# A change to a kernel

A Trainium2 kernel in raw Bass. Each change is traced through the code before it is run; then its result is given, and at the end why.

## The inputs

From the reference program:

~~~python
D_MODEL = 1024
BATCH = 1
SEQ = 512
DEPTH = 2
ATT_HEADS = 8
ATT_KV_GROUPS = 2
ATT_HPG = ATT_HEADS // ATT_KV_GROUPS
HEAD_DIM = 64
D_ATT = ATT_HEADS * HEAD_DIM
D_KV = ATT_KV_GROUPS * HEAD_DIM
N_BRANCH = 3
CMP_LEN = 32
CMP_STRIDE = 16
CMP_HIDDEN = 256
SLC_BLOCK = 64
SLC_TOPN = 16
WINDOW = 512
Q_BLOCK = 128
SEL_FORCE = 1.0e4
REL_BUCKETS = 32
REL_MAX_DIST = 128
GMLP_GROUPS = 4
GMLP_GROUP_DIM = 64
D_GMLP = GMLP_GROUPS * GMLP_GROUP_DIM
GMLP_CHUNK = 128
SSM_HEADS = 4
SSM_HEAD_DIM = 64
D_SSM = SSM_HEADS * SSM_HEAD_DIM
SSM_GROUPS = 2
SSM_STATE = 128
SSM_CONV = 4
SSM_CHUNK = 256
D_XBC = D_SSM + 2 * SSM_GROUPS * SSM_STATE
D_MIX = D_ATT + D_GMLP + D_SSM
D_ATT_IN = D_ATT + 6 * D_KV + ATT_HEADS * N_BRANCH
D_GMLP_IN = 2 * D_GMLP
D_SSM_IN = D_SSM + D_XBC + SSM_HEADS
D_IN = D_ATT_IN + D_GMLP_IN + D_SSM_IN
D_FF = 2816
N_SUB = 3
ALPHA = (2 * DEPTH) ** 0.25
BETA = (8 * DEPTH) ** -0.25
LN_EPS = 1e-5
_first_inputs = first_inputs
D_MIX_2 = D_MODEL
def setup_inputs(seed=0):
    out = dict(first_inputs(seed))
    for name, value in second_inputs(seed + 1).items():
        if name != "x":
            out[name + "_2"] = value
    return out
def setup_inputs(seed=0):
    import zlib
    import numpy as np
    out = dict(_drawn_inputs(seed))
    spreads = {}
    factors = {'dn_norm_g_2': 5.558, 'sc_norm_g_2': 3.063, 'norm2_g_2': 2.956, 'final_norm_g_2': 2.863}
    for name, (base, spread) in spreads.items():
        noise = np.random.default_rng([zlib.crc32(name.encode()), seed]).standard_normal(out[name].shape)
        drawn = base * np.exp(spread * noise) if base else spread * noise
        out[name] = __import__('jax').numpy.asarray(drawn.astype(out[name].dtype))
    for name, factor in factors.items():
        out[name] = (out[name] * factor).astype(out[name].dtype)
    return out
~~~

## The kernel

This version passes the check below. Parts that the changes do not touch are left out, as marked.

~~~python
import math
from collections import namedtuple
from contextlib import ExitStack, contextmanager
import numpy as np
import concourse.bass as bass
from concourse import mybir
F32 = mybir.dt.float32
F32R = mybir.dt.float32r
ALU = mybir.AluOpType
ACT = mybir.ActivationFunctionType
AX = mybir.AxisListType
P = 128
T = 512
TT = T // P
D = 1024
DT = D // P
# ... lines 17 to 22 left out
HEADS, GROUPS, HD = 8, 2, 64
HPG = HEADS // GROUPS
# ... lines 25 to 36 left out
D_SSM, SH, SG, NSTATE, SCONV = 256, 4, 2, 128, 4
# ... lines 38 to 44 left out
DH, DHD, DCONV = 4, 128, 4
DW = DH * DHD
SCW, SCCONV = 512, 3
SCT = SCW // P
# ... lines 49 to 100 left out
    return nc.inline_tensor(np.ascontiguousarray(value, np.float32), name=name).ap()
# ... lines 102 to 106 left out
def product(pe, out, stationary, moving, first, last):
# ... lines 108 to 111 left out
def low_part(dve, low, value, high):
    return dve.tensor_tensor(low, value, high.bitcast(F32), ALU.subtract)
def chain(engine, sem):
    done = [0]
    def link(instruction):
        done[0] += 1
        instruction.then_inc(sem, 1)
        engine.wait_ge(sem, done[0])
        return instruction
    return link
def setup(nc, M, I, ahead, hid):
    order = [2, 0, 3, 1]
    with stage(nc, "setup", "consts tri_landed onehot x_landed rel_landed mask_row turned copied tape_ready tape_copied "
# ... lines 125 to 130 left out
        ada, part = sb("ada_chunks", 4, DT, T), sb("ada_part", 2, T)
# ... lines 132 to 270 left out
ADA_K, ADA_PARTS = 2, 3
class Ada:
    def __init__(self, M, I, columns, finished):
        self.columns, self.finished = columns, finished
        self.M, self.I, self.pieces = M, I, len(columns) * (DT // ADA_K)
# ... lines 276 to 280 left out
    def sum(self, dve, S, n):
        chunk, k = n // (DT // ADA_K), ADA_K * (n % (DT // ADA_K))
        part = self.part[:, chunk % ADA_PARTS, :]
# ... lines 284 to 302 left out
        for part, l, s in self.finished:
# ... lines 304 to 307 left out
        M = self.M
        link = chain(dve, S.mod_chain)
        dve.wait_ge(S.ada_column, len(self.columns))
        for part, l, s, at in self.places()[0]:
# ... lines 312 to 338 left out
        for part, l, s, at in self.places()[0]:
# ... lines 340 to 361 left out
class Down:
    SLOTS = 4
    def __init__(self, nc, memory, tag, M, I, boundary, w_down, raw, rows_high, rows_low, following, gate=None, gate_there=False, extra=0):
        sb = tensors(nc, memory, tag + "_")
        self.following, self.gate_there, self.extra = following, gate_there, extra
        self.nc, self.M, self.I, self.boundary = nc, M, I, boundary
# ... lines 368 to 376 left out
    def load_vectors(self, sp, S, gate_free=False):
        M, I, b = self.M, self.I, self.boundary
# ... lines 379 to 452 left out
    def square_act(self, act, S, i, column, bias=None):
        M = self.M
# ... lines 455 to 460 left out
        M = self.M
# ... lines 462 to 468 left out
        M, kind = self.M, self.boundary.kind
# ... lines 470 to 490 left out
        M = self.M
# ... lines 492 to 504 left out
        M = self.M
# ... lines 506 to 511 left out
    def low_norm(self, dve, S, i):
        M = self.M
        tokens = slice(i * P, (i + 1) * P)
        dve.wait_ge(S.h_high, i + 1)
        if i >= TT - 2:
            return low_part(dve, half_tile(M, M.h_low, i, 0), half_bank(M, i, 0), half_tile(M, M.h_high, i, 0)).then_inc(S.h_low, 1)
        low_part(dve, M.h_low[:, :, tokens], M.ps[:, 2 * i:2 * i + 2, :].rearrange("p c (d n) -> p (c d) n", n=P),
                 M.h_high[:, :, tokens]).then_inc(S.h_low, 1)
# ... lines 520 to 530 left out
    def rstd_dve(self, dve, S, column, rstd, n):
        dve.wait_ge(S.root_ready, n + 1)
# ... lines 533 to 535 left out
        M = self.M
# ... lines 537 to 552 left out
        M, kind = self.M, self.boundary.kind
# ... lines 554 to 596 left out
        M = self.M
# ... lines 598 to 635 left out
        self.M, self.I, self.layer, self.sub = M, I, layer, sub
# ... lines 637 to 641 left out
        x, M = self.M.xr[:, i, :], self.M
# ... lines 643 to 658 left out
def ffn(nc, M, I, tag, w_gate, w_up, w_down, boundary, mine, ahead=None, ada=None, residual=None, hid=None, carried=True):
# ... lines 660 to 662 left out
    with ExitStack() as memory, stage(nc, tag, signals, mine) as (block, S):
# ... lines 664 to 793 left out
        def _(dve):
            def split(f):
                dve.wait_ge(S.wide_high, f)
                low_part(dve, w_low[:, f % 2], M.raw[:, f % 2], w_high[:, f % 2]).then_inc(S.wide_split, 1)
# ... lines 798 to 802 left out
            def low_rows(f):
# ... lines 804 to 807 left out
                low_part(dve, hid_low[:, f % 4], hid[:, f, :], hid_high[:, f % 4]).then_inc(S.rows_split, 1)
# ... lines 809 to 854 left out
class Chunks:
    WIDTH = 256
    def __init__(self, nc, memory, tag, M, pieces, landed):
        self.M, self.pieces, self.landed = M, pieces, landed
# ... lines 859 to 879 left out
    def first_low(self, dve, S):
        cols = slice(0, self.width[0])
        for k in range(1, DT):
# ... lines 883 to 885 left out
            low_part(dve, self.low[:, 0, k, cols], self.raw[:, 0, k, cols], self.high[:, 0, k, cols]).then_inc(S.first_split, 1)
# ... lines 887 to 890 left out
    def round_low(self, dve, S, c):
        dve.wait_ge(S.w_high, c)
        cols = slice(0, self.width[c])
        low_part(dve, self.low[:, c % 2, :, cols], self.raw[:, c % 2, :, cols], self.high[:, c % 2, :, cols]).then_inc(S.w_split, 1)
    def parts(self, c, k, cols):
        return self.high[:, c % 2, k, cols], self.low[:, c % 2, k, cols]
def project(nc, M, I, tag, chunks, tiles, others=(), mine=None, ahead=None, dve_steps=None, act_steps=None, residual=None, pe_steps=None,
# ... lines 898 to 900 left out
    def evacuated(n):
        return engine_of[:n + 1].count(engine_of[n])
    signals = "product act_evacuated dve_evacuated others_landed step_chain conv_done first_high first_split" + SPLIT_SIGNALS + CARRY_SIGNALS
    signals += (RESIDUAL_SIGNALS if residual else "") + more
    with ExitStack() as memory, stage(nc, tag, signals, mine) as (block, S):
        W = Chunks(nc, memory, tag, M, chunks, mine.landed)
        done = {"act": S.act_evacuated, "dve": S.dve_evacuated}
# ... lines 908 to 924 left out
        def _(pe):
            for n, (c, cols, i, _, _) in enumerate(tiles):
# ... lines 927 to 930 left out
                if n >= banks:
                    pe.wait_ge(done[engine_of[n - banks]], evacuated(n - banks))
# ... lines 933 to 944 left out
                mm.then_inc(S.product, 1)
        @block.scalar
        def _(act):
            W.first_high(act, S)
            W.round_high(act, S, 1)
            for n, (c, _, i, engine, evacuate) in enumerate(tiles):
                if engine == "act":
                    act.wait_ge(S.product, n + 1)
                    evacuate(act, M.ps[:, n % banks, :], i).then_inc(S.act_evacuated, 1)
                if act_steps and n in act_steps:
                    act_steps[n](act, S)
                if n == last_tile[c] and c + 2 < len(chunks):
                    act.wait_ge(S.product, n + 1)
                    W.round_high(act, S, c + 2)
        @block.vector
        def _(dve):
# ... lines 961 to 963 left out
            for n, (c, _, i, engine, evacuate) in enumerate(tiles):
                if engine == "dve":
                    dve.wait_ge(S.product, n + 1)
                    evacuate(dve, M.ps[:, n % banks, :], i).then_inc(S.dve_evacuated, 1)
                if dve_steps and n in dve_steps:
                    dve.wait_ge(done[engine], evacuated(n))
# ... lines 970 to 989 left out
def mixer1_tiles(A, order):
# ... lines 991 to 994 left out
    def blocks(j, g):
        def evacuate(dve, ps, i):
            for parity in range(2):
                half = ps[HD * parity:HD * (parity + 1)]
                ins = dve.tensor_copy(A.blk[HD * parity:HD * (parity + 1), j, :, g, 0:N_CMP], bass.AP(
                    tensor=half.tensor, offset=half.offset + parity,
                    ap=[list(half.ap[0]), [2, CMP_LEN // 2], [CMP_STRIDE, N_CMP]]))
            return ins
# ... lines 1003 to 1048 left out
PAIRS = CMP_LEN // 2
# ... lines 1050 to 1073 left out
def mixer1_attend(nc, M, A, I, l, mine, ahead):
# ... lines 1075 to 1083 left out
    def evacuated(n):
        return engine_of[:n + 1].count(engine_of[n])
    signals = ("scores biased shifted probs turned first_copied second_copied pv mixed norm_chain product act_evacuated dve_evacuated "
               "cleared conv_chain convolved dt_chain dt_size dt_exp dt_plus dt_ln first_high first_split" + SPLIT_SIGNALS)
    with ExitStack() as memory, stage(nc, f"attn_{l}", signals, mine) as (block, S):
# ... lines 1089 to 1094 left out
        done = {"act": S.act_evacuated, "dve": S.dve_evacuated}
# ... lines 1096 to 1112 left out
        def _(pe):
# ... lines 1114 to 1145 left out
            def dense(half):
                for n, begin, end in (plan[half] if half < 2 * N else []):
# ... lines 1148 to 1150 left out
                    if begin == 0 and n >= 2:
                        pe.wait_ge(done[engine_of[n - 2]], evacuated(n - 2))
# ... lines 1153 to 1162 left out
                    if end == DT:
                        mm.then_inc(S.product, 1)
# ... lines 1165 to 1178 left out
        def evacuate(engine, e, half):
            for n in (ended(half - 1) if 1 <= half <= 2 * N else []):
                if engine_of[n] == engine:
                    e.wait_ge(S.product, n + 1)
                    if n == first_silz:
                        e.wait_ge(S.convolved, XT)
                    tiles[n][4](e, M.ps[:, 6 + n % 2, :], tiles[n][2]).then_inc(done[engine], 1)
# ... lines 1186 to 1196 left out
        def _(act):
# ... lines 1198 to 1204 left out
            def copy(m):
                act.wait_ge(S.turned, 2 * m + 1)
                if m >= 2:
                    act.wait_ge(S.pv, m - 1)
                act.copy(turned[:, m % 2, 0, 0:keys(m)], M.ps[:, 2, 0:keys(m)]).then_inc(S.first_copied, 1)
            def dense(half):
                evacuate("act", act, half)
                for c, q in next_pieces(half):
                    high, _, raw = piece(c, q)
                    act.wait_ge(S.product, last_tile[c - 2] + 1)
# ... lines 1215 to 1238 left out
        def _(dve):
# ... lines 1240 to 1253 left out
            def copy(m):
                dve.wait_ge(S.turned, 2 * m + 2)
                if m >= 2:
                    dve.wait_ge(S.pv, m - 1)
                dve.tensor_copy(turned[:, m % 2, 1, 0:keys(m)], M.ps[:, 3, 0:keys(m)]).then_inc(S.second_copied, 1)
# ... lines 1259 to 1278 left out
            def dense(half):
                evacuate("dve", dve, half)
                for c, q in next_pieces(half):
                    high, low, raw = piece(c, q)
                    dve.wait_ge(S.w_high, split_count(c) - PIECES + q + 1)
                    low_part(dve, low, raw, high).then_inc(S.w_split, 1)
            def convolve(c):
                dve.wait_ge(S.dve_evacuated, evacuated(c))
# ... lines 1287 to 1297 left out
            def positions(j):
                dve.wait_ge(S.dve_evacuated, evacuated(XT + 2 * j + 1))
# ... lines 1300 to 1312 left out
            for k in range(DT):
                dve.wait_ge(S.first_high, k + 1)
                low_part(dve, W.low[:, 0, k], W.raw[:, 0, k], W.high[:, 0, k]).then_inc(S.first_split, 1)
# ... lines 1316 to 1344 left out
def mixer1_rest(nc, M, A, I, l, mine, ahead):
# ... lines 1346 to 1348 left out
    both = GROUPS * pitch
    half = PAIRS // 2
    with ExitStack() as memory, stage(
# ... lines 1352 to 1356 left out
        square, xdt, decay = sb("square", SG, T), sb("xdt", TT, D_SSM), sb("decay", SH, starts[-1] + P)
# ... lines 1358 to 1382 left out
        def _(pe):
# ... lines 1384 to 1407 left out
            def outputs(g):
# ... lines 1409 to 1411 left out
                else:
                    pe.wait_ge(S.gated, 2)
                for k in range(TT):
                    for h in range(hpg * g, hpg * (g + 1)):
                        mm = pe.matmul(M.ps[HD * (h % hpg):HD * (h % hpg + 1), 2, k * P:T], xdt[:, k, h * HD:(h + 1) * HD],
                                       decay[:, h, starts[k]:starts[k] + T - k * P], start=(k == 0), stop=(k == TT - 1),
                                       skip_group_check=True)
# ... lines 1419 to 1457 left out
            def turn_local(pair):
                pe.wait_ge(S.gated, pair + 1)
# ... lines 1460 to 1466 left out
            def sums_col():
                pe.matmul(M.ps[:, 2, 0:TT * SH], tri[:, 0:P], A.a[:].rearrange("p i h -> p (i h)"), start=True, stop=False,
                          skip_group_check=True)
# ... lines 1470 to 1489 left out
            def keys_values():
                pe.wait_ge(S.h_copied, 1)
                pe.wait_ge(S.gated, 1)
# ... lines 1493 to 1501 left out
            def square_sums():
                pe.wait_ge(S.squared, SG)
# ... lines 1504 to 1553 left out
        def _(act):
# ... lines 1555 to 1569 left out
            def copy(i):
                act.wait_ge(S.turned, i + 1)
                if i:
                    act.wait_ge(S.values, i)
                act.copy(turned_c[0:N_CMP, 0:HPG * P], M.ps[0:N_CMP, 6, :]).then_inc(S.first_copied, 1)
            def high_local(pair):
                act.wait_ge(S.local_turned, pair + 1)
                act.copy(M.h_high[:, n_local + pair, :], M.ps[:, 1, :]).then_inc(S.local_high, 1)
            def high_mix(i):
                act.wait_ge(S.values, i + 1)
                act.copy(M.h_high[:, 0:n_local, tokens(i)], mixed).then_inc(S.mix_high, 1)
            def squares(g):
                act.wait_ge(S.y_gated, g + 1)
                act.activation(square[:, g, :], xbc[:, g, :], ACT.Square).then_inc(S.squared, 1)
            act.activation(A.uv[:, :, 0:D_GMLP], A.uv[:, :, 0:D_GMLP], ACT.Gelu_apprx_tanh).then_inc(S.u_ready, 1)
            act.wait_ge(S.var_ready, 1)
            act.activation(rstd[:], rstd[:], ACT.Sqrt).then_inc(S.root_ready, 1)
# ... lines 1587 to 1616 left out
            act.activation(root[:], root[:], ACT.Sqrt).then_inc(S.root_ready, 1)
            copy(3)
            for g in range(SG):
                act.wait_ge(S.ssd_ready, g + 1)
                act.copy(M.h_high[:, n_ssd + g, :], xbc[:, g, :]).then_inc(S.ssd_high, 1)
            high_mix(3)
        @block.vector
        def _(dve):
            link = chain(dve, S.chain)
            spread = lambda ap: ap.unsqueeze(2).to_broadcast([P, HEADS, N_CMP])
            def weigh(g, k):
                n, w, at = TT * g + k, T - k * P, starts[k]
                heads = decay[:, hpg * g:hpg * (g + 1), at:at + w]
# ... lines 1630 to 1632 left out
                dve.tensor_tensor(heads, heads, M.ps[:, 0, 0:w].unsqueeze(1).to_broadcast([P, hpg, w]), ALU.mult).then_inc(S.weighted, 1)
            def probabilities(i):
                s, d = score_c[:, i], denom_c[:, i, :]
                dve.wait_ge(S.scores, i + 1)
                for g in range(GROUPS):
                    heads = slice(HPG * g, HPG * (g + 1))
# ... lines 1639 to 1644 left out
                dve.tensor_tensor(s, s, spread(d), ALU.subtract).then_inc(S.shifted, 1)
# ... lines 1646 to 1654 left out
            def copy(i):
                dve.wait_ge(S.turned, i + 1)
                if i:
                    dve.wait_ge(S.values, i)
                dve.tensor_copy(turned_c[0:N_CMP, HPG * P:], M.ps[0:N_CMP, 7, :]).then_inc(S.second_copied, 1)
            def low_mix(i):
                dve.wait_ge(S.mix_high, i + 1)
                low_part(dve, M.h_low[:, 0:n_local, tokens(i)], mixed, M.h_high[:, 0:n_local, tokens(i)]).then_inc(S.mix_low, 1)
# ... lines 1663 to 1669 left out
            def gate(pair):
# ... lines 1671 to 1676 left out
                ins.then_inc(S.gated, 1)
            def low_local(pair):
                dve.wait_ge(S.local_high, pair + 1)
                low_part(dve, M.h_low[:, n_local + pair, :], M.ps[:, 1, :], M.h_high[:, n_local + pair, :]).then_inc(S.local_low, 1)
# ... lines 1681 to 1700 left out
            def ws_mask():
                dve.wait_ge(S.ws_turned, 1)
                dve.tensor_tensor(wsT[:], M.ps[:, 3, :].rearrange("p (g t) -> p g t", g=GG),
                                  tri[:, 0:P].unsqueeze(1).to_broadcast([P, GG, P]), ALU.mult).then_inc(S.ws_copied, 1)
# ... lines 1705 to 1725 left out
            def invert():
                dve.wait_ge(S.root_ready, 2)
# ... lines 1728 to 1740 left out
            dve.wait_ge(S.root_ready, 1)
# ... lines 1742 to 1797 left out
def mix_out(nc, M, I, tag, w_out, boundary, mine, ahead, gate=None):
    with ExitStack() as memory, stage(nc, tag, "first_scaled first_high first_split" + DOWN_SIGNALS, mine) as (block, S):
# ... lines 1800 to 1807 left out
        half = lambda w, c: w[:, c * T:(c + 1) * T]
# ... lines 1809 to 1830 left out
        def _(act):
            for c in range(2):
# ... lines 1833 to 1836 left out
                act.copy(half(down.high[0], c), half(down.raw[0], c)).then_inc((S.first_high, S.rows_high)[c], 1)
# ... lines 1838 to 1841 left out
        def _(dve):
# ... lines 1843 to 1845 left out
            if scaled:
                dve.wait_ge(*down.landed(0))
                for c in range(2):
                    raw = half(down.raw[0], c)
                    dve.tensor_tensor(raw, raw, half(gate, c), ALU.mult).then_inc((S.first_scaled, S.rows_scaled)[c], 1)
            for c in range(2):
                dve.wait_ge((S.first_high, S.rows_high)[c], 1)
                low_part(dve, half(down.low[0], c), half(down.raw[0], c), half(down.high[0], c)).then_inc((S.first_split, S.rows_split)[c], 1)
# ... lines 1854 to 1864 left out
        A = Memory()
        A.layer = l
        sb = tensors(nc, outer, f"a{l}_")
        A.mix, A.mix_local = sb("mix", TT, HEADS * HD), sb("mix_local", TT, D_GMLP + D_SSM)
        A.gate = A.mix_local[:].rearrange("p i n -> p (i n)")[:, 0:D]
# ... lines 1870 to 1904 left out
def mixer2_project(nc, M, A, I, l, mine, ahead):
    cols = lambda a, n: slice(a, a + n)
    def copy(engine, dst):
        return lambda e, ps, i: (e.copy if engine == "act" else e.tensor_copy)(dst, ps)
# ... lines 1909 to 1941 left out
    def normalise(dve, S, link, u):
        dve.wait_ge(S.root_ready, u + 1)
        dve.tensor_tensor(A.qkv[:, u, :], A.qkv[:, u, :], A.inverse[:, u % 4, :], ALU.mult).then_inc(S.scaled, 1)
    def conv_silu(u):
        def step(act, S):
            act.wait_ge(S.conv_done, u + 1)
            act.activation(A.qkv[:, u, :], A.qkv[:, u, :], ACT.Silu).then_inc(S.silu_done, 1)
            if u < 2 * DH:
# ... lines 1950 to 1952 left out
                act.activation(A.sq[:, u % 4, :], A.qkv[:, u, :], ACT.Square).then_inc(S.square_ready, 1)
            if u >= 3 and u % 2 and u < 2 * DH + 2:
# ... lines 1955 to 1961 left out
                for v in (u - 3, u - 2):
                    act.wait_ge(S.log_ready, v + 1)
                    act.activation(A.inverse[:, v % 4, :], A.inverse[:, v % 4, :], ACT.Exp, scale=-0.5).then_inc(S.root_ready, 1)
        return step
    def sums(u):
        def step(pe, S):
# ... lines 1968 to 1970 left out
            pe.matmul(M.ps[:, 4 + u % 4, :], M.ones[:], A.sq[:, u % 4, :], start=True, stop=True).then_inc(S.summed, 1)
# ... lines 1972 to 1994 left out
        link(dve.scalar_tensor_tensor(out=A.dt_r[:], in0=A.dt_u[:], scalar=-1.0, in1=A.dt_e[:], op0=ALU.add, op1=ALU.subtract))
# ... lines 1996 to 2006 left out
    def gain(n):
        def step(dve, S, link):
            half, i = n // TT, n % TT
# ... lines 2010 to 2029 left out
    project(nc, M, I, f"proj2_{l}", mixer2_chunks(I.w_in_2[l]), tiles, others=others, mine=mine, ahead=ahead,
            dve_steps=dve_steps, act_steps=act_steps, pe_steps=pe_steps, banks=4,
            more=" steps_turned silu_done square_ready summed log_ready root_ready scaled one_plus exp_ready ln_ready")
GATED = 3 * SCT
# ... lines 2034 to 2038 left out
def gated_ahead(nc, M, tag, w_in):
    return Ahead(nc, tag, lambda sp, landed: [gated_load(sp, M, landed, w_in, e) for e in range(4)], 4)
def mixer2_delta(nc, M, A, I, l, mine, ahead):
    UNITS = TT * LEVELS
    sequence = [e for c in range(SCT) for e in ([3 * c, 3 * c + 1, 3 * c + 2] + ([GATED + c - 1] if c else []))] + [GATED + SCT - 1]
# ... lines 2044 to 2050 stand in the diff
        landed = mine.landed
        tri = M.tri[:, 3 * P:4 * P]
        head = lambda ap, h: ap[:, h * P:(h + 1) * P]
        heads = lambda ap: ap.rearrange("p (h c) -> p h c", h=DH)
        cols = lambda ap, i: ap[:, DH * i:DH * (i + 1)].unsqueeze(2).to_broadcast([P, DH, P])
        g_all = A.g[:].rearrange("p i h -> p (i h)")
        beta_all = A.beta[:].rearrange("p i h -> p (i h)")
        q, k, v = (A.qkv[:, DH * n:DH * (n + 1), :] for n in range(3))
        tok = lambda ap, h, i: ap[:, h, i * P:(i + 1) * P]
        X = k.rearrange("p h t -> p (h t)").rearrange("p (i n) -> p i n", i=TT)
        Y = v.rearrange("p h t -> p (h t)").rearrange("p (i n) -> p i n", i=TT)
# ... lines 2062 to 2065 left out
        by_act = lambda e: e >= GATED or e % 2 == 0
        done = lambda e: S.act_evacuated if by_act(e) else S.dve_evacuated
        evacuated = lambda e: sum(by_act(f) == by_act(e) for f in sequence[:place[e] + 1])
        gated_dst = lambda e: (A.scT[:, e // 3, :], A.gate_c[:, (e // 3) % 2, :], A.prod[:, (e // 3) % 2, SCCONV - 1:])[e % 3]
        @block.sync
        def _(sp):
# ... lines 2072 to 2074 left out
            sp.wait_ge(S.w_split, GATED)
            ahead.load(sp)
        @block.tensor
        def _(pe):
            def dense(*numbers):
                for n in numbers:
                    e = sequence[n]
                    if n >= 2:
                        pe.wait_ge(done(sequence[n - 2]), evacuated(sequence[n - 2]))
                    if n == 1:
                        pe.wait_ge(S.gains, 1)
                    if e >= GATED:
                        pe.wait_ge(S.squared, e - GATED + 1)
# ... lines 2088 to 2093 left out
                    mm.then_inc(S.product, 1)
            pe.matmul(M.ps[:, 7, 0:16], tri, g_all, start=True, stop=True)
            pe.matmul(M.ps[:, 7, 16:32], M.ones[:], g_all, start=True, stop=True).then_inc(S.sums, 1)
            for i in range(TT):
# ... lines 2098 to 2103 left out
                if i >= 1:
                    pe.wait_ge(S.lt_ready, i)
                for h in range(DH):
                    pe.transpose(head(M.ps[:, 1], h), beta_all[:, DH * i + h:DH * i + h + 1].to_broadcast([P, P]), M.ident[:])
                for h in range(DH):
                    mm = pe.matmul(head(M.ps[:, 2], h), tok(k, h, i), tok(k, h, i), start=True, stop=True)
                mm.then_inc(S.kk, 1)
                if i >= 1:
                    pe.wait_ge(S.qk_ready, i)
                for h in range(DH):
                    mm = pe.matmul(head(M.ps[:, 3], h), tok(k, h, i), tok(q, h, i), start=True, stop=True)
                mm.then_inc(S.qk, 1)
                if i >= 1:
                    pe.wait_ge(S.nat_ready, i)
                for h in range(DH):
                    mm = pe.transpose(head(M.ps[:, 4], h), tok(k, h, i), M.ident[:])
                mm.then_inc(S.k_turned, 1)
                if i >= 1:
                    pe.wait_ge(S.prep_free, i)
                for h in range(DH):
                    mm = pe.transpose(head(M.ps[:, 5], h), tok(v, h, i), M.ident[:])
                mm.then_inc(S.v_turned, 1)
                dense(i)
# ... lines 2127 to 2132 stand in the diff
                    pe.wait_ge(S.x_copied, u - 2 * TT + 1)
                for h in range(DH):
                    if n:
                        mm = pe.matmul(head(M.ps[:, first_bank(u)], h), head(A.BT[:, i], h), head(X[:, i], h), start=True, stop=True)
                    else:
                        mm = pe.transpose(head(M.ps[:, first_bank(u)], h), head(A.BT[:, i], h), M.ident[:])
                mm.then_inc(S.t1, 1)
            def updates(u):
# ... lines 2141 to 2144 left out
                for h in range(DH):
                    mm = pe.matmul(head(M.ps[:, first_bank(u)], h), head(T1[:, i], h), head(Y[:, i], h), start=True, stop=True)
                mm.then_inc(S.x_up, 1)
            def turn_inverse(u):
                i = u % TT
                pe.wait_ge(S.xy_ready, u + 1)
                if u >= TT + 3:
                    pe.wait_ge(S.x_copied, u - TT - 2)
# ... lines 2153 to 2159 stand in the diff
                if u % 2 and 4 + u // 2 < len(sequence) - 1:
                    dense(4 + u // 2)
                if u:
                    updates(u - 1)
                if TT <= u - 2 < UNITS - TT:
                    turn_inverse(u - 2)
            dense(len(sequence) - 1)
            for i in range(TT):
                b = first_bank(UNITS + i)
                pe.wait_ge(S.xy_ready, min(UNITS, UNITS - 2 + i))
                if i == 3:
                    pe.wait_ge(S.u_copied, 1)
                    pe.wait_ge(S.w_copied, 1)
                for h in range(DH):
                    mm = pe.matmul(head(M.ps[:, b], h), head(Y[:, i], h), head(A.vb[:, i], h), start=True, stop=True)
                mm.then_inc(S.u_ready, 1)
                for h in range(DH):
                    mm = pe.matmul(head(M.ps[:, b + 1], h), head(A.kbg[:, i], h), head(Y[:, i], h), start=True, stop=True)
                mm.then_inc(S.w_ready, 1)
            def turn_output(i):
                pe.wait_ge(S.o_normed, i + 1)
                if i >= 2:
                    pe.wait_ge(S.mix_ready, i - 1)
# ... lines 2183 to 2208 stand in the diff
            turn_output(TT - 1)
        @block.scalar
        def _(act):
            def high(e):
                act.wait_ge(landed[e % 4], 16 * (e // 4 + 1))
                if e >= 2:
                    act.wait_ge(S.product, place[e - 2] + 1)
                act.copy(w_high[:, e % 2], raw(e)).then_inc(S.w_high, 1)
            def evacuate(n):
                e = sequence[n]
                if by_act(e):
                    act.wait_ge(S.product, n + 1)
                    if e >= GATED:
                        if e > GATED:
                            act.wait_ge(S.sc_scaled, e - GATED)
                        act.activation(A.sc_root[:], tile_bank(n), ACT.Ln, scale=1.0 / P, bias=A.eps[:, 1:2]).then_inc(S.act_evacuated, 1)
                        act.wait_ge(S.act_evacuated, evacuated(e))
                        act.activation(A.sc_root[:], A.sc_root[:], ACT.Exp, scale=-0.5).then_inc(S.sc_root, 1)
                    else:
                        if e // 3 >= 2 and e % 3:
                            act.wait_ge(S.gated, e // 3 - 1)
# ... lines 2230 to 2242 stand in the diff
                if n > 1:
                    act.wait_ge(S.x_up, u - 2 * TT + 1)
                act.copy(T1[:, i], M.ps[:, first_bank(u)]).then_inc(S.t1_copied, 1)
            def copy_inverse(u):
                act.wait_ge(S.y_turned, u - TT + 1)
                act.copy(X[:, u % TT], M.ps[:, first_bank(u) + 1]).then_inc(S.x_copied, 1)
# ... lines 2249 to 2252 left out
            for i in range(TT):
# ... lines 2254 to 2257 left out
                evacuate(i)
                act.wait_ge(S.q_scaled, i + 1)
            for u in range(UNITS):
                if u >= TT:
                    copy(u)
                if TT <= u - 2 < UNITS - TT:
# ... lines 2264 to 2276 stand in the diff
            for i in range(TT):
                act.wait_ge(S.o, i + 1)
                for h in range(DH):
                    ins = act.activation(head(A.rows, h), head(M.ps[:, 1 + i % 2], h), ACT.Square, accum_out=A.root[:, DH * i + h:DH * i + h + 1])
                ins.then_inc(S.o_squared, 1)
                act.wait_ge(S.o_squared, i + 1)
                cols_i = A.root[:, DH * i:DH * (i + 1)]
                act.activation(cols_i, cols_i, ACT.Sqrt, scale=1.0 / DHD, bias=A.eps[:, 1:2]).then_inc(S.root_ready, 1)
                if i:
                    high_output(i - 1)
            high_output(TT - 1)
        @block.vector
        def _(dve):
            link, gate_link = chain(dve, S.chain), chain(dve, S.gate_chain)
# ... lines 2291 to 2302 stand in the diff
                dve.tensor_tensor(A.scT[:, c, :], y, A.scT[:, c, :], ALU.mult).then_inc(S.gated, 1)
            def evacuate(n):
                e = sequence[n]
                if e >= GATED:
                    c = e - GATED
                    dve.wait_ge(S.sc_root, c + 1)
                    dve.scalar_tensor_tensor(out=A.scT[:, c, :], in0=A.scT[:, c, :], scalar=A.sc_g[:, c:c + 1], in1=A.sc_root[:],
                                             op0=ALU.mult, op1=ALU.mult).then_inc(S.sc_scaled, 1)
                    return
                if not by_act(e):
                    dve.wait_ge(S.product, n + 1)
                    if e // 3 >= 2 and e % 3:
                        dve.wait_ge(S.gated, e // 3 - 1)
# ... lines 2316 to 2323 stand in the diff
            dve.wait_ge(S.sums, 1)
            link(dve.tensor_copy(A.G[:], M.ps[:, 7, 0:16]))
            link(dve.tensor_copy(A.gain[:, 0:16], M.ps[:, 7, 0:16]))
            link(dve.tensor_tensor(A.gain[:, 16:32], M.ps[:, 7, 16:32], A.G[:], ALU.subtract))
            dve.tensor_copy(A.gain[:, 32:48], M.ps[:, 7, 16:32]).then_inc(S.gains, 1)
            dve.wait_ge(S.gain_exp, 1)
            link(dve.tensor_tensor(A.bg[:], A.gain[:, 0:16], beta_all, ALU.mult))
            for i in range(TT):
                D, LT = A.D[:, i], A.LT[:, i]
                dve.wait_ge(S.rows_exp, i + 1)
                link(dve.tensor_tensor(heads(D), heads(M.ps[:, 0]), cols(A.G, i), ALU.subtract))
                dve.scalar_tensor_tensor(out=heads(D), in0=heads(D), scalar=0.0, in1=M.mask_neg[:].unsqueeze(1).to_broadcast(
                    [P, DH, P]), op0=ALU.min, op1=ALU.add).then_inc(S.diff, 1)
                if i:
                    evacuate(i - 1)
                dve.wait_ge(S.decay, i + 1)
                dve.wait_ge(S.kk, i + 1)
                link(dve.tensor_tensor(LT, M.ps[:, 2], D, ALU.mult))
# ... lines 2342 to 2347 stand in the diff
                dve.tensor_tensor(heads(A.kbg[:, i]), heads(M.ps[:, 4]), cols(A.bg, i), ALU.mult)
                dve.tensor_tensor(heads(A.kdec[:, i]), heads(M.ps[:, 4]), cols(A.gain[:, 16:32], i), ALU.mult
# ... lines 2350 to 2367 stand in the diff
                if n == 0:
                    dve.wait_ge(S.t1, u + 1)
                    dve.tensor_tensor(heads(X[:, i]), eye, heads(M.ps[:, b]), ALU.subtract).then_inc(S.xy_ready, 1)
                else:
# ... lines 2372 to 2390 stand in the diff
                dve.wait_ge(S.root_ready, i + 1)
                link(dve.reciprocal(A.root[:, DH * i:DH * (i + 1)], A.root[:, DH * i:DH * (i + 1)]))
                dve.wait_ge(S.o_copied, i + 1)
                dve.tensor_tensor(heads(A.mix[:, i, :]), heads(A.mix[:, i, :]), cols(A.root, i), ALU.mult).then_inc(S.o_normed, 1)
            def low_output(i):
# ... lines 2396 to 2420 stand in the diff
            low_output(TT - 2)
            low_output(TT - 1)
def mixer2(nc, M, I, l, mine, ahead):
    with ExitStack() as outer:
        A = Memory()
        A.layer = l
        sb = tensors(nc, outer, f"b{l}_")
        A.mix, A.scT = sb("mix", TT, DW), sb("scT", SCT, T)
        rows_ahead = out_ahead(nc, M, f"out2_{l}", I.w_out_2[l], False)
        with ExitStack() as memory:
# ... lines 2431 to 2433 left out
            A.sc_w, A.sc_g, A.eps = sb("sc_w", SCCONV, SCT), sb("sc_g", SCT), sb("eps", 2)
            delta_ahead = gated_ahead(nc, M, f"delta_{l}", I.w_in_2[l])
            with ExitStack() as inner:
# ... lines 2437 to 2440 left out
                A.sq, A.inverse = sb("sq", 4, T), sb("inverse", 4, T)
# ... lines 2442 to 2445 left out
                A.qk, A.kdec, A.kbg, A.vb = sb("qk", TT, DW), sb("kdec", TT, DW), sb("kbg", TT, DW), sb("vb", TT, DW)
# ... lines 2447 to 2456 left out
        M = Memory()
        M.xr = sb("xr", TT, D)
        M.h_high, M.h_low = sr("h_high", DT, T), sr("h_low", DT, T)
        M.ident, M.tri, M.ones = sb("ident", P), sb("tri", T + 3 * P), sb("ones", P)
        M.raw = sb("raw", 2, 2 * D)
        M.first_high, M.first_low = sr("first_high", 2 * P), sr("first_low", 2 * P)
        M.stat, M.nmean, M.rstd = sb("stat", 16), sb("nmean", TT), sb("rstd", 2 * TT)
        M.ps = memory.enter_context(nc.psum_tensor("m_ps", [P, 8, T], F32))
# ... lines 2465 to 2502 left out
        M.levels, M.mask_neg = sb("levels", LEVELS, P), sb("mask_neg", P)
# ... lines 2504 to 2530 left out
~~~

## The check

Each version is built for the chip and then run in the instruction-level simulator with its race detector on. The run must end, and the outputs must be finite and agree with the reference within bounds. A version can fail by a data race, a semaphore race, a deadlock, NaN or inf, wrong values, a read of memory that it has not written, or a refusal by the build. The simulator fills memory that was never written with NaN and refuses most reads of bytes that still belong to an earlier tile.

## Change 1, to the kernel above

~~~diff
--- before.py
+++ after.py
@@ -2044,7 +2044,7 @@
     place = {e: n for n, e in enumerate(sequence)}
     with ExitStack() as memory, stage(nc, f"delta_{l}", "sums chain gains gain_exp g_rows diff decay rows_exp q_scaled kk qk "
                "lt_ready qk_ready k_turned v_turned nat_ready masked t1 t1_copied x_up xy_ready y_turned x_copied u_ready w_ready u_copied w_copied "
-               "ws v_new o o_squared o_copied o_normed s_add s_ready root_ready prep_free mix_turned mix_high mix_ready sc_high "
+               "ws state_read v_new o o_squared o_copied o_normed s_add s_ready root_ready prep_free mix_turned mix_high mix_ready sc_high "
                "w_high w_split product act_evacuated dve_evacuated gated squared sc_root sc_scaled pad gate_chain", mine) as (block, S):
         sr = rounded(nc, memory, f"delta_{l}_")
         w_high, w_low = sr("w_high", 2, DT, P), sr("w_low", 2, DT, P)
@@ -2127,6 +2127,8 @@
             def first_product(u):
                 n, i = u // TT, u % TT
                 pe.wait_ge(S.masked, u + 1)
+                if u == 2:
+                    pe.wait_ge(S.prep_free, TT)
                 if u >= 3:
                     pe.wait_ge(S.xy_ready, u - 2)
                 if n >= 2:
@@ -2153,7 +2155,6 @@
                 for h in range(DH):
                     mm = pe.transpose(head(M.ps[:, first_bank(u) + 1], h), head(Y[:, i], h), M.ident[:])
                 mm.then_inc(S.y_turned, 1)
-            pe.wait_ge(S.prep_free, TT)
             for u in range(UNITS + 1):
                 if u < UNITS:
                     first_product(u)
@@ -2183,26 +2184,30 @@
                 for h in range(DH):
                     mm = pe.transpose(head(M.ps[:, 4 + i % 2], h), head(A.mix[:, i], h), M.ident[:])
                 mm.then_inc(S.mix_turned, 1)
-            pe.wait_ge(S.u_copied, TT)
-            pe.wait_ge(S.w_copied, TT)
             for i in range(TT):
+                pe.wait_ge(S.u_copied, TT if i else 1)
+                pe.wait_ge(S.w_copied, TT if i else 2)
+                out = M.ps[:, 1 + i % 2]
                 if i:
                     pe.wait_ge(S.s_ready, i)
                     for h in range(DH):
                         mm = pe.matmul(head(M.ps[:, 0], h), head(A.wT[:, i], h), head(A.state, h), start=True, stop=True)
                     mm.then_inc(S.ws, 1)
+                    if i >= 2:
+                        pe.wait_ge(S.o_copied, i - 1)
+                    for h in range(DH):
+                        mm = pe.matmul(head(out, h), tok(q, h, i), head(A.state, h), start=True, stop=False, skip_group_check=True)
+                    mm.then_inc(S.state_read, 1)
                     pe.wait_ge(S.v_new, i)
-                if i >= 2:
-                    pe.wait_ge(S.o_copied, i - 1)
                 vn = A.v_new if i else A.u[:, 0]
                 if i < TT - 1:
                     for h in range(DH):
                         mm = pe.matmul(head(M.ps[:, 3], h), head(A.kdec[:, i], h), head(vn, h), start=True, stop=True)
                     mm.then_inc(S.s_add, 1)
+                if i == 0:
+                    pe.wait_ge(S.w_copied, TT)
                 for h in range(DH):
-                    if i:
-                        pe.matmul(head(M.ps[:, 1 + i % 2], h), tok(q, h, i), head(A.state, h), start=True, stop=False)
-                    mm = pe.matmul(head(M.ps[:, 1 + i % 2], h), head(A.qk[:, i], h), head(vn, h), start=(i == 0), stop=True)
+                    mm = pe.matmul(head(out, h), head(A.qk[:, i], h), head(vn, h), start=(i == 0), stop=True, skip_group_check=True)
                 mm.then_inc(S.o, 1)
                 if i:
                     turn_output(i - 1)
@@ -2230,13 +2235,20 @@
                         act.copy(gated_dst(e), tile_bank(n)).then_inc(S.act_evacuated, 1)
                 if e < GATED and e + 2 < GATED:
                     high(e + 2)
-                before = sequence[n - 1] if n else GATED
-                if before < GATED and before % 3 == 2:
-                    c = before // 3
-                    act.wait_ge(S.gated, c + 1)
-                    if c:
-                        act.wait_ge(S.product, place[GATED + c - 1] + 1)
-                    act.activation(A.sq[:], A.scT[:, c, :], ACT.Square).then_inc(S.squared, 1)
+            def square(n):
+                e = sequence[n]
+                if e >= GATED or e % 3 < 2:
+                    return
+                c = e // 3
+                act.wait_ge(S.gated, c + 1)
+                if c:
+                    act.wait_ge(S.product, place[GATED + c - 1] + 1)
+                act.activation(A.sq[:], A.scT[:, c, :], ACT.Square).then_inc(S.squared, 1)
+            def high_gated(c):
+                act.wait_ge(S.sc_scaled, c + 1)
+                if c == 0:
+                    act.wait_ge(S.product, place[GATED - 1] + 1)
+                act.copy(M.h_high[:, DH + c, :], A.scT[:, c, :]).then_inc(S.sc_high, 1)
             def copy(u):
                 n, i = u // TT, u % TT
                 act.wait_ge(S.t1, u + 1)
@@ -2264,13 +2276,13 @@
                     copy_inverse(u - 2)
                 if u >= 3 and u % 2 and 4 + (u - 3) // 2 < len(sequence) - 1:
                     evacuate(4 + (u - 3) // 2)
+                if u >= 4 and u % 2 == 0 and 2 + (u - 4) // 2 < len(sequence) - 1:
+                    square(2 + (u - 4) // 2)
             evacuate(len(sequence) - 1)
             for i in range(TT):
                 act.wait_ge(S.w_ready, i + 1)
                 act.copy(A.wT[:, i], M.ps[:, first_bank(UNITS + i) + 1]).then_inc(S.w_copied, 1)
-            for c in range(SCT):
-                act.wait_ge(S.sc_scaled, c + 1)
-                act.copy(M.h_high[:, DH + c, :], A.scT[:, c, :]).then_inc(S.sc_high, 1)
+                high_gated(i)
             def high_output(i):
                 act.wait_ge(S.mix_turned, i + 1)
                 act.copy(M.h_high[:, 0:DH, i * P:(i + 1) * P], heads(M.ps[:, 4 + i % 2])).then_inc(S.mix_high, 1)
@@ -2291,12 +2303,18 @@
             def low(e):
                 dve.wait_ge(S.w_high, e + 1)
                 low_part(dve, w_low[:, e % 2], raw(e), w_high[:, e % 2]).then_inc(S.w_split, 1)
-            def gated_convolution(c):
-                for e in range(3 * c, 3 * c + 3):
-                    dve.wait_ge(done(e), evacuated(e))
+            def gated_convolution(n, half):
+                e = sequence[n]
+                if e >= GATED or e % 3 < 2:
+                    return
+                c = e // 3
                 x, y = A.prod[:, c % 2, :], A.gate_c[:, c % 2, :]
-                gate_link(dve.tensor_tensor(x[:, SCCONV - 1:], x[:, SCCONV - 1:], y, ALU.mult))
-                gate_link(dve.tensor_scalar(y, x[:, 0:T], A.sc_w[:, 0, c:c + 1], None, ALU.mult))
+                if half == 0:
+                    for part in range(3 * c, 3 * c + 3):
+                        dve.wait_ge(done(part), evacuated(part))
+                    gate_link(dve.tensor_tensor(x[:, SCCONV - 1:], x[:, SCCONV - 1:], y, ALU.mult))
+                    gate_link(dve.tensor_scalar(y, x[:, 0:T], A.sc_w[:, 0, c:c + 1], None, ALU.mult))
+                    return
                 for j in range(1, SCCONV):
                     gate_link(dve.scalar_tensor_tensor(out=y, in0=x[:, j:j + T], scalar=A.sc_w[:, j, c:c + 1], in1=y,
                                                        op0=ALU.mult, op1=ALU.add))
@@ -2316,8 +2334,19 @@
                     dve.tensor_copy(gated_dst(e), tile_bank(n)).then_inc(S.dve_evacuated, 1)
                 if e + 2 < GATED:
                     low(e + 2)
-                if e % 3 == 2:
-                    gated_convolution(e // 3)
+            eye = M.ident[:].unsqueeze(1).to_broadcast([P, DH, P])
+            def mask(u):
+                n, i = u // TT, u % TT
+                if n:
+                    dve.wait_ge(S.t1, u - TT + 1)
+                else:
+                    dve.wait_ge(S.lt_ready, i + 1)
+                    dve.wait_ge(S.qk_ready, i + 1)
+                dve.tensor_tensor(heads(A.BT[:, i]), heads(A.LT[:, i]), M.levels[:, n, :].unsqueeze(1).to_broadcast([P, DH, P]),
+                                  ALU.mult).then_inc(S.masked, 1)
+                if n == 0:
+                    dve.wait_ge(S.masked, u + 1)
+                    link(dve.tensor_tensor(heads(Y[:, i]), eye, heads(A.BT[:, i]), ALU.subtract))
             low(0)
             gate_link(dve.memset(A.prod[:, :, 0:SCCONV - 1], 0.0))
             low(1)
@@ -2342,6 +2371,10 @@
                 dve.tensor_tensor(LT, LT, M.ps[:, 1], ALU.mult).then_inc(S.lt_ready, 1)
                 dve.wait_ge(S.qk, i + 1)
                 dve.tensor_tensor(A.qk[:, i], M.ps[:, 3], D, ALU.mult).then_inc(S.qk_ready, 1)
+                if i == TT - 1:
+                    dve.wait_ge(S.v_turned, TT)
+                    for u in range(2):
+                        mask(u)
                 dve.tensor_tensor(q[:, :, i * P:(i + 1) * P], q[:, :, i * P:(i + 1) * P], heads(A.rows[:]), ALU.mult
                                   ).then_inc(S.q_scaled, 1)
                 dve.wait_ge(S.k_turned, i + 1)
@@ -2350,18 +2383,6 @@
                                   ).then_inc(S.nat_ready, 1)
                 dve.wait_ge(S.v_turned, i + 1)
                 dve.tensor_tensor(heads(A.vb[:, i]), heads(M.ps[:, 5]), cols(beta_all, i), ALU.mult).then_inc(S.prep_free, 1)
-            dve.wait_ge(S.prep_free, TT)
-            dve.wait_ge(S.lt_ready, TT)
-            eye = M.ident[:].unsqueeze(1).to_broadcast([P, DH, P])
-            def mask(u):
-                n, i = u // TT, u % TT
-                if n:
-                    dve.wait_ge(S.t1, u - TT + 1)
-                dve.tensor_tensor(heads(A.BT[:, i]), heads(A.LT[:, i]), M.levels[:, n, :].unsqueeze(1).to_broadcast([P, DH, P]),
-                                  ALU.mult).then_inc(S.masked, 1)
-                if n == 0:
-                    dve.wait_ge(S.masked, u + 1)
-                    link(dve.tensor_tensor(heads(Y[:, i]), eye, heads(A.BT[:, i]), ALU.subtract))
             def update(u):
                 n, i = u // TT, u % TT
                 b = first_bank(u)
@@ -2372,19 +2393,27 @@
                     dve.wait_ge(S.xy_ready, u - TT + 1)
                     dve.wait_ge(S.x_up, u - TT + 1)
                     dve.tensor_tensor(Y[:, i], Y[:, i], M.ps[:, b], ALU.subtract).then_inc(S.xy_ready, 1)
-            mask(0)
-            mask(1)
             evacuate(TT - 1)
             for u in range(UNITS):
                 if u + 2 < UNITS:
                     mask(u + 2)
                 update(u)
-                if u >= 3 and u % 2 and 4 + (u - 3) // 2 < len(sequence) - 1:
-                    evacuate(4 + (u - 3) // 2)
+                n = 4 + (u - 3) // 2
+                if u >= 3 and u % 2 and n < len(sequence) - 1:
+                    evacuate(n)
+                if u >= 1 and u % 2 and 2 <= n - 1 < len(sequence) - 1:
+                    gated_convolution(n - 1, 0)
+                if u >= 2 and u % 2 == 0 and 2 <= n - 1 < len(sequence) - 1:
+                    gated_convolution(n - 1, 1)
             evacuate(len(sequence) - 1)
+            def low_gated(c):
+                dve.wait_ge(S.sc_high, c + 1)
+                low_part(dve, M.h_low[:, DH + c, :], A.scT[:, c, :], M.h_high[:, DH + c, :])
             for i in range(TT):
                 dve.wait_ge(S.u_ready, i + 1)
                 dve.tensor_copy(A.u[:, i], M.ps[:, first_bank(UNITS + i)]).then_inc(S.u_copied, 1)
+                if i:
+                    low_gated(i - 1)
             def gate_output(i):
                 dve.wait_ge(S.o_squared, i + 1)
                 dve.tensor_tensor(A.mix[:, i, :], M.ps[:, 1 + i % 2], A.silz[:, i, :], ALU.mult).then_inc(S.o_copied, 1)
@@ -2396,25 +2425,25 @@
                 dve.wait_ge(S.mix_high, i + 1)
                 tokens = slice(i * P, (i + 1) * P)
                 low_part(dve, M.h_low[:, 0:DH, tokens], heads(M.ps[:, 4 + i % 2]), M.h_high[:, 0:DH, tokens]).then_inc(S.mix_ready, 1)
-            def low_gated(c):
-                dve.wait_ge(S.sc_high, c + 1)
-                low_part(dve, M.h_low[:, DH + c, :], A.scT[:, c, :], M.h_high[:, DH + c, :])
             state, vn = heads(A.state[:]), A.v_new[:]
             for i in range(TT):
                 if i:
                     dve.wait_ge(S.ws, i)
                     dve.tensor_tensor(vn, A.u[:, i], M.ps[:, 0], ALU.subtract).then_inc(S.v_new, 1)
-                    gate_output(i - 1)
                 if i < TT - 1:
-                    dve.wait_ge(S.s_add, i + 1)
                     if i:
-                        dve.wait_ge(S.o, i + 1)
+                        dve.wait_ge(S.state_read, i)
                         dve.wait_ge(S.s_ready, i)
                         link(dve.tensor_tensor(state, state, cols(A.gain[:, 32:48], i), ALU.mult))
+                        dve.wait_ge(S.s_add, i + 1)
                         dve.tensor_tensor(A.state[:], A.state[:], M.ps[:, 3], ALU.add).then_inc(S.s_ready, 1)
                     else:
+                        dve.wait_ge(S.s_add, i + 1)
                         dve.tensor_copy(A.state[:], M.ps[:, 3]).then_inc(S.s_ready, 1)
-                low_gated(i)
+                if i:
+                    gate_output(i - 1)
+                else:
+                    low_gated(TT - 1)
                 if i >= 2:
                     low_output(i - 2)
             gate_output(TT - 1)
~~~

### Trace

1. The diff, hunk by hunk.
 - Signals: adds `state_read`.
 - PE `first_product`: the wait `prep_free >= TT` moves from before the loop to `u == 2`.
 - PE recurrence: the waits on `u_copied` and `w_copied` are weakened for i=0. The q·state products move ahead of `v_new`. The `out` matmuls get `skip_group_check=True`. Banks 0, 3 and 1+i%2.
 - ACT: `square(n)` is split from `evacuate`. `high_gated` moves among the `wT` copies (A.sq, scT, h_high).
 - DVE: the convolution is cut into halves. `mask(0)` and `mask(1)` move into prep trip 3. `low_gated` is interleaved with the `A.u` copies. The state decay waits on `state_read`.

2. Sizes. TT=4, DH=4, SCT=4, GATED=12. `sequence` = 0,1,2,3,4,5,12,6,7,8,13,9,10,11,14,15. LEVELS is left out. Unit 0 inverts only the first level (`eye - B`), and doubling to 128 rows needs seven levels, so UNITS=28. The definition of `first_bank` is also left out.

3. Do the delayed squares hang? `square(n)` runs at u=2n, so n=2,5,9,13 run at u=4,10,18,26. PE asks for `squared` 1,2,3 at `dense(6)`, `dense(10)`, `dense(14)`, at u=5,13,21, and for 4 after its loop. The convolution halves run on DVE at u=2n-3 and 2n-2: 1/2, 7/8, 15/16, 23/24. Each precedes its square. The square at u=26 is reached only with UNITS=28; 24 units would hang, which agrees with step 2. No cycle here.

4. Do the split convolutions lose their slots? DVE's `evacuate` comes before half 0 at an odd u, and none lies before half 1 at the next even u. ACT and DVE writers for e=7,8,10,11 still wait `gated >= e // 3 - 1`. A.sq is protected by `product >= place[GATED + c - 1] + 1`, which is 7, 11, 15. Closed.

5. Are the early masks safe? `Y` is the storage of v. `dve.wait_ge(S.v_turned, TT)` lets all v transposes finish first. LT and D are covered by `lt_ready` and `qk_ready` at i+1. In prep trip 3, `masked` 1 and 2 are issued before DVE reads bank 4 (`nat_ready`) and bank 5 (`prep_free`). So `first_product(0)` and `first_product(1)` may use only banks 0 to 3. The last reads of banks 0 and 2 are wrapped in `link`. This is safe only if units with u%3 == 2 own banks 4 and 5, which is what `if u == 2` guards.

6. How do the unit banks rotate? `xy_ready >= u - 2` for u>=3, `x_copied >= u - TT - 2`, and the tail's `min(UNITS, UNITS - 2 + i)` with its `i == 3` waits on the first copies all describe three pairs reused every third unit. Prep uses banks 0 to 5. The wait on `gains`, whose source is bank 7, before dense 1 places the dense tiles on 6 and 7. The unit pairs are therefore {0,1}, {2,3}, {4,5}.

7. Does the tail respect this? Units 28,29,30,31 have u%3 = 1,2,0,1. By step 5, i=1 owns {4,5}. Bank 3 then belongs to i=0 and i=3 in the natural order, or to i=2 if the first two pairs are swapped. The w product goes to `b + 1`. For i=3 it writes bank 3 and raises `w_ready` to 4, then ACT reads it with `act.copy(A.wT[:, i], M.ps[:, first_bank(UNITS + i) + 1])` and raises `w_copied` to 4.

8. What orders the next writer of bank 3? At recurrence i=0, PE waits `u_copied >= 1` and `w_copied >= 2`, then writes `head(M.ps[:, 3], h)` for `s_add`. The wait `w_copied >= TT` comes only after those four matmuls. At `w_copied` = 2 ACT has copied wT[0] and wT[1], and wT[3] (or wT[2] in the swapped order) is still to be read out of bank 3. ACT also runs `high_gated(1)` and `high_gated(2)` first, so it lags. The removed waits at TT were the guard. Nothing else on PE waits for that copy. PE write and ACT read of bank 3 are unordered. The Trainium skill's PSUM page says such an access pair on one bank and quadrant collides, and must be semaphore-guarded by bank.

9. Could another layout rescue the value 2? It needs i=1 (u%3 == 2) on {2,3}. Then {4,5} belongs to u=0 or u=1, whose first product writes bank 4 while DVE still has the trip-3 reads of bank 4 ahead, with only `masked` waited for. That is a race as well. Every layout with the three-pair rotation has one.

10. Is the state update ordered? `state_read` rises after `ws` and the q·state matmuls of the same i. DVE waits for it before decaying the state. `s_add` is waited for before bank 3 is read. PE rewrites bank 3 at i=1 only after `s_ready >= 1`. Out bank 1 is reused at i=3 after `o_copied >= 2`. Closed.

11. Does the accumulation survive? For i>=1 four heads each issue `start=True, stop=False` into one bank, columns 0:128 up to 384:512 of the same partitions. Only then do the four `start=False` matmuls follow. The PSUM page of the Trainium skill says a start clears the written bits of the whole 2 KiB bank on the quadrants written. Head 1's start clears head 0's bits, and so on, leaving only head 3 marked. The qk products of heads 0,1,2 then overwrite q·state. `skip_group_check=True` hides this from a check. The old order closed each head's pair before the next start. Chunks 1 to 3 come out wrong and finite.

12. `high_gated(0)` waits `product >= 14`, past every dense read of h_high. `low_gated(c)` follows `sc_high`, and `low_gated(3)` runs after ACT's fourth copy. Closed.

13. Ranking. The wrong accumulation of step 11 is certain, but shows only when the outputs are compared. The unordered access of steps 7 to 9 is met earlier, at the first trip of the recurrence, and the race detector should report it first. It rests on a rotation inferred from waits, so wrong values remain the strong second. The forecast is a data race on PSUM bank 3.

Verdict before the run: it fails with a data race (chance of passing: 3 in 100).

### Result

The version failed with a data race.

~~~text
PsumBankConflict: PSUM bank conflict (core 0): Activation READ(m_ps) and the earlier PE WRITE(m_ps) both use PSUM bank 3, partitions 0-31, and nothing orders them: the earlier instruction is PE instruction #11220 and engine Activation is only synchronized with PE instructions through #11216.
Prior Instruction I-20622 :  PE Matmult out=[dt.float32@m_ps_set+1920:[[4096, 128], [1, 128]]] in=[dt.float32@b0_D_set+384:[[2048, 128], [1, 128]], dt.float32@b0_kdec_set+384:[[2048, 128], [1, 128]]] start_tensor_calc=True stop_tensor_calc=True tile_size=(128, 128) tile_position=(0, 0)  update:S[delta_0_s_add]++1
Current Instruction I-20932 : ACT TensorCopy wait:S[delta_0_w_ready]>=4 out=[dt.float32@b0_LT_set+1536:[[2048, 128], [1, 512]]] in=[dt.float32@m_ps_set+1536:[[4096, 128], [1, 512]]]  update:S[delta_0_w_copied]++1
~~~

## Trying a fix

Step 8 found it: the Activation READ fills wT[3] (LT+1536, `w_ready` 4); PE #11220 is head 3's `s_add` write, four past #11216. All of `w_copied` must precede bank 3's rewrite. Step 11's separate accumulation fault is mended too: one start per bank.

~~~diff
--- before.py
+++ after.py
@@ -2187,5 +2187,5 @@
             for i in range(TT):
                 pe.wait_ge(S.u_copied, TT if i else 1)
-                pe.wait_ge(S.w_copied, TT if i else 2)
+                pe.wait_ge(S.w_copied, TT)
                 out = M.ps[:, 1 + i % 2]
                 if i:
@@ -2197,5 +2197,5 @@
                         pe.wait_ge(S.o_copied, i - 1)
                     for h in range(DH):
-                        mm = pe.matmul(head(out, h), tok(q, h, i), head(A.state, h), start=True, stop=False, skip_group_check=True)
+                        mm = pe.matmul(head(out, h), tok(q, h, i), head(A.state, h), start=(h == 0), stop=False, skip_group_check=True)
                     mm.then_inc(S.state_read, 1)
                     pe.wait_ge(S.v_new, i)
@@ -2205,6 +2205,4 @@
                         mm = pe.matmul(head(M.ps[:, 3], h), head(A.kdec[:, i], h), head(vn, h), start=True, stop=True)
                     mm.then_inc(S.s_add, 1)
-                if i == 0:
-                    pe.wait_ge(S.w_copied, TT)
                 for h in range(DH):
                     mm = pe.matmul(head(out, h), head(A.qk[:, i], h), head(vn, h), start=(i == 0), stop=True, skip_group_check=True)
~~~

With four copies counted, ACT has left banks 1 and 3 before the recurrence writes either; ACT's copies need no later PE result, so no cycle arises. Head 0's start clears the bank's bits, heads 1 to 3 overwrite, and all four qk products add. The main risks are the written-bit model and a later hidden race in the reordered recurrence; the printed waits close each order recounted. Chance of passing: 85 in 100.

The patched version passed the check.

The pass bears out the two edits together: no conflict is reported and the outputs agree. The start edit had no run of its own, and the patched version was not run on a chip. The patch cures both faults. It gives up only the first state product's overlap with the last two `wT` copies; `u_copied >= 1` at i=0 and the early q·state products stay. That bank 1 is free rests on the left-out `first_bank`.

## Why change 1 failed

The deciding rule is the message's, and the Trainium skill's PSUM page has it too: two engines on one bank and quadrant need an order. Before change 1, `pe.wait_ge(S.w_copied, TT)` before the loop supplied it. On a chip the copy could get wrong or overwritten wT data, or a `PSUM_COLLISION`; not run.

The trace in hindsight. The forecast was right. Step 8 decided it, with the bank layout from steps 6 and 7, inferred because `first_bank` is left out; step 2's UNITS=28 is inferred too. The message confirms the natural layout, i=3 on bank 3, so the swapped order and step 9's alternatives fall away.

Step 10 errs: "Out bank 1 is reused at i=3 after `o_copied >= 2`". `1 + i % 2` gives bank 2 at i=3; bank 1 is reused at i=2, after `o_copied >= 1`. The closure survives.

Step 11's second fault follows from the written-bits rule it cites; the failing run stopped before showing it. The patched version lacks it: from i=1 on, `start=(h == 0)` clears the bank's bits once per trip, before the other heads write. No run had the fault alone, so its wrong values were never seen.

To carry over. When a wait for all copies is weakened to a smaller count, list which trip's copy last reads each PSUM bank the next phase writes, and check that the new count includes it. When accumulation pairs in one bank are split apart, check that no later start clears an open group's bits.
